# A change to a kernel

A Trainium2 kernel in raw Bass for eight cores. Each change is traced through the code before it is run; then its result is given, and at the end why.

## The inputs

From the reference program:

~~~python
D_MODEL = 1024
BATCH = 1
SEQ = 512
DEPTH = 1
DEC_BATCH = 8
DEC_SEQ = 1
PAST_LEN = 512
PAGE_SIZE = 128
HEAD_DIM = 64
HEADS_PER_GROUP = 4
DIL_GROUPS = ((128, 1), (512, 4), (2048, 16))
N_ATT_GROUPS = len(DIL_GROUPS)
ATT_WIDTH = N_ATT_GROUPS * HEADS_PER_GROUP * HEAD_DIM
ATT_OUT = HEADS_PER_GROUP * HEAD_DIM
QBLOCK = 128
POOL_WINDOWS = (2, 4, 8, 16)
N_POOL_GROUPS = len(POOL_WINDOWS)
POOL_WIDTH = D_MODEL // 2
POOL_GROUP = POOL_WIDTH // N_POOL_GROUPS
POOL_BUF = max(POOL_WINDOWS) - 1
SSM_WIDTH = D_MODEL // 2
SSM_GROUP_CH = 16
SSM_GROUPS = SSM_WIDTH // SSM_GROUP_CH
SSM_STATE = 64
N_BRANCH = 3
IN_COLS = 3 * ATT_WIDTH + POOL_WIDTH + SSM_WIDTH + N_BRANCH * D_MODEL
SPLIT_POINTS = (ATT_WIDTH, 2 * ATT_WIDTH, 3 * ATT_WIDTH,
                3 * ATT_WIDTH + POOL_WIDTH, 3 * ATT_WIDTH + POOL_WIDTH + SSM_WIDTH)
D_FF = ((8 * D_MODEL + 3 * 256 - 1) // (3 * 256)) * 256
ALPHA = (2 * DEPTH) ** 0.25
BETA = (8 * DEPTH) ** -0.25
LN_EPS = 1e-5
~~~

The reference program's inputs, by name, type and shape, before any split over the cores:

~~~text
x_prompt: float32 [1, 512, 1024]
x_sample: float32 [8, 1, 1024]
cache_k_w128: float32 [1, 8, 128, 4, 64]
cache_v_w128: float32 [1, 8, 128, 4, 64]
cache_k_w512: float32 [1, 8, 512, 4, 64]
cache_v_w512: float32 [1, 8, 512, 4, 64]
cache_k_w2048: float32 [1, 8, 512, 4, 64]
cache_v_w2048: float32 [1, 8, 512, 4, 64]
state_pool: float32 [1, 8, 15, 512]
state_ssm_re: float32 [1, 8, 32, 64]
state_ssm_im: float32 [1, 8, 32, 64]
w_in: float32 [1, 1024, 6400]
pool_w: float32 [1, 4, 128, 128]
pool_scale: float32 [1, 512]
ssm_lambda_re: float32 [1, 32, 64]
ssm_lambda_im: float32 [1, 32, 64]
ssm_b_re: float32 [1, 32, 64, 16]
ssm_b_im: float32 [1, 32, 64, 16]
ssm_c_re: float32 [1, 32, 16, 64]
ssm_c_im: float32 [1, 32, 16, 64]
ssm_d: float32 [1, 512]
ssm_log_step: float32 [1, 32]
ssm_w_glu: float32 [1, 512, 512]
w_br_att: float32 [1, 256, 1024]
w_br_pool: float32 [1, 512, 1024]
w_br_ssm: float32 [1, 512, 1024]
w_out: float32 [1, 1024, 1024]
ln1_g: float32 [1, 1024]
ln1_b: float32 [1, 1024]
ffn_w_gate: float32 [1, 1024, 2816]
ffn_w_up: float32 [1, 1024, 2816]
ffn_w_down: float32 [1, 2816, 1024]
ln2_g: float32 [1, 1024]
ln2_b: float32 [1, 1024]
~~~

## The kernel

This version passes the check below. Parts that the changes do not touch are left out, as marked.

~~~python
import math
from contextlib import ExitStack
import numpy as np
import concourse.bass as bass
from concourse import mybir
F32 = mybir.dt.float32
I32 = mybir.dt.int32
ALU = mybir.AluOpType
ACT = mybir.ActivationFunctionType
AX = mybir.AxisListType
P = 128
CORES = 8
D = 1024
SEQ, DEC = 512, 8
KD = D // P
FF = 2816
KF = FF // P
N_GROUPS, HEADS, E = 3, 4, 64
WINDOWS = (128, 512, 2048)
DILATION = (1, 4, 16)
PAST = 512
POOL_W = (2, 4, 8, 16)
PBUF = 15
MIX = 512
ATT = N_GROUPS * HEADS * E
COL_K, COL_V, COL_POOL, COL_SSM, COL_GATE = ATT, 2 * ATT, 3 * ATT, 3 * ATT + MIX, 3 * ATT + 2 * MIX
CH = 8
OWN = SEQ // CH
T = OWN + 1
COLS = SEQ + 1
PARTNER0, OWN0 = SEQ - 2 * OWN, SEQ - OWN
W1 = 2 * OWN + 1
SPLIT = 256
ALPHA = 2.0 ** 0.25
EPS = 1e-5
BIG = 1e30
ROUND = 1.5 * 2.0 ** 23
SLOPE = [[2.0 ** (-8.0 * (HEADS * g + h + 1) / 12) for h in range(HEADS)] for g in range(N_GROUPS)]
KEYS = SEQ + 2 * OWN + OWN
HALF_COLS, QUART = D // 2, D // 4
WIDE = HALF_COLS + QUART
PAIRS = 16
DKEYS = (P, P, PAST // DILATION[2])
DK = sum(DKEYS)
DCOLS = DK + N_GROUPS
TILES = 4
QUAD = P // TILES
KORDER = (0, 4, 1, 5, 2, 6, 3, 7)
FFW = 512
N_FF = -(-FF // FFW)
def group_table():
# ... lines 52 to 55 left out
    out += [("K1", KD, [(win, COL_K + 256 + P * h) for h in range(2)]),
# ... lines 57 to 59 left out
            ("POOL", KD, [(win, COL_POOL + P * g) for g in range(4)])]
    for b, name in ((0, "GA"), (1, "GP"), (2, "GS")):
        out += [(name, KD, [(win, COL_GATE + D * b + P * o) for o in range(8)])]
    for name, w, k in (("BP", "w_br_pool", 4), ("GLU", "ssm_w_glu", 4), ("BA", "w_br_att", 2), ("BS", "w_br_ssm", 4), ("OUT", "w_out", KD)):
# ... lines 64 to 69 left out
GROUPS = group_table()
INDEX = {name: n for n, (name, _, _) in enumerate(GROUPS)}
BLOCKS_OF = {name: k * len(panels) for name, k, panels in GROUPS}
FIRST = {}
for _name, _, _ in GROUPS:
    FIRST[_name] = sum(BLOCKS_OF[n] for n in FIRST)
N_BLOCKS = sum(BLOCKS_OF.values())
CHUNK = 16
N_CHUNKS = N_BLOCKS // CHUNK
assert N_BLOCKS % CHUNK == 0
IN_HALVES = ("Q", "KV2", "GLU")
ROWS = {name: (k, len(panels)) for name, k, panels in GROUPS
        if name in ("GA", "GP", "GS", "BP", "BS", "BA", "OUT", "DN") or name[:2] == "FF"}
TAKEN = {"GA": 6, "GP": 6, "GS": 6}
TAKEN.update({f"FF{i}": 6 for i in range(N_FF)})
TAKEN["DN"] = 18
def k_order(name):
    return KORDER if name == "OUT" or name[:2] == "FF" else tuple(range(ROWS[name][0]))
PANELS, PANEL_OF_CHUNK, TILED_CHUNK, LAST_TILED = {}, {}, {}, {}
TAKEN_CHUNK, LAST_TAKEN = {}, {}
_whole = _halves = 0
for _name, _k, _panels in GROUPS:
    if _name in ROWS:
        assert FIRST[_name] % CHUNK == 0 and BLOCKS_OF[_name] % CHUNK == 0
        for _c in range(FIRST[_name] // CHUNK, (FIRST[_name] + BLOCKS_OF[_name]) // CHUNK):
            TILED_CHUNK[_c] = 1 + max([0, *TILED_CHUNK.values(), *LAST_TILED.values()])
            if _c < (FIRST[_name] + TAKEN.get(_name, 0) * len(_panels)) / CHUNK:
                LAST_TAKEN[_name] = TAKEN_CHUNK[_c] = len(TAKEN_CHUNK) + 1
        if _name == "DN":
            TILED_CHUNK[_c] += 1
        LAST_TILED[_name] = TILED_CHUNK[_c] + (_name in TAKEN and _name != "DN")
    else:
        for _j in range(len(_panels)):
            _whole, _halves = _whole + (_name not in IN_HALVES), _halves + (_name in IN_HALVES)
            for _b in range(_k):
                PANEL_OF_CHUNK[(FIRST[_name] + _j * _k + _b) // CHUNK] = (_whole, _halves)
        PANELS[_name] = (0, _halves) if _name in IN_HALVES else (_whole, 0)
VEC = {}
for _name, _n in (("ln1_g", 8), ("ln1_b", 8), ("ln2_g", 8), ("ln2_b", 8), ("pool_scale", 4), ("ssm_d", 4), ("lam_re", 16),
                  ("lam_im", 16), ("log_step", 16), ("h0_re", 16), ("h0_im", 16), ("rfix", 8)):
    _at = sum(s.stop - s.start for s in VEC.values())
    VEC[_name] = slice(_at, _at + _n)
N_VEC = sum(s.stop - s.start for s in VEC.values())
X_PIECES = 2
X_BLOCKS = KD // X_PIECES
IDLE = {"start": 6, "m": 4, "x1": 4}
AFTER = {"K00": [("bt", 0)], "K01": [("v", 0), ("bt", 1)], "V00": [("v", 1), ("bt", 2)], "K1": [("v", 2)], "Q": [("bt", 3)],
         "KV2": [("v", 3), ("vtok",)], "POOL": [("scores", 0)]}
INSIDE = {("GA", 3): [("scores", 1)], ("GA", 7): [("turn", 0)], ("GP", 3): [("turn", 1), ("dscores",)], ("GP", 7): [("y",)],
          ("GS", 1): [("dturn",)], ("GS", 2): [("pm",)], ("GS", 4): [("pv",)]}
TAKEN_SIDE = {name: n % 2 for n, name in enumerate(TAKEN)}
RING0 = FREE0 = 7
AREAS = {"u": (9, 1), "x": (14, 2), "early": (21, 4)}
LATE_CONSTANTS = 45
def chunk_slots():
    free, slots, n = list(range(RING0)), [], RING0
    starts = {first: count for first, count in AREAS.values()}
    for i in range(N_CHUNKS):
        if i in starts:
            free = list(range(n, n + starts[i])) + free
            n += starts[i]
        slots.append(free.pop(0))
        free.append(slots[-1])
    return slots
def build(nc, io):
    ctx = ExitStack()
    with ctx:
        place = [((nc.sbuf_base + 31) // 32) * 32]
        def region(size):
            where = place[0]
            place[0] += (size + 31) // 32 * 32
            return where
        def at(name, shape, dt=F32, offset=None):
            where = region(4 * int(np.prod(shape[1:]))) if offset is None else offset
            return nc.alloc_sbuf_tensor_at(name, shape, dt, offset=where)
        class Area:
            def __init__(self, size):
                self.start, self.next, self.end = region(size), 0, size
            def at(self, name, shape, dt=F32):
                t = at(name, shape, dt, self.start + self.next)
                self.next += (4 * int(np.prod(shape[1:])) + 31) // 32 * 32
                assert self.next <= self.end, (name, self.next)
                return t
        class Over:
            def __init__(self, start, end):
                self.next, self.end = start, end
            def at(self, name, shape):
                t = at(name, shape, F32, self.next)
                self.next += (4 * int(np.prod(shape[1:])) + 31) // 32 * 32
                assert self.next <= self.end, (name, self.next)
                return t
        ring_slots = [at(f"ring{n}", [P, CHUNK * P]) for n in range(RING0)]
        vec = at("vec", [P, N_VEC])
        ones = at("ones", [P, P])
        small = at("small", [P, 32])
        tg = at("tg", [P, 3, WIDE])
        stat = at("stat", [P, 2, 6])
        rstat = at("rstat", [P, 2, TILES, 6])
        mv = at("mv", [P, 2, 2])
        std_t = at("std_t", [P, 2])
        rstd = at("rstd", [P, 2])
        eye2 = at("eye2", [P, P])
        same = at("same", [P, 2, P])
        mask = at("mask", [P, 2, TILES])
        k_out = tg[:, 2, 0:6 * T].rearrange("p (o t) -> p o t", o=6)
        upool = at("upool", [P, 4, T])
        diff = at("diff", [P, 4, T])
        yp = at("yp", [P, 4, T])
        gel = at("gel", [P, 4, T])
        gtmp = at("gtmp", [P, 4, T])
        both_y = region(4 * 6 * T + 32)
        ys = at("ys", [P, 4, T], F32, both_y)
        ya = at("ya", [P, 2, T], F32, both_y + 4 * 4 * T + 16)
        v_out = at("v_out", [P, 6, T], F32, both_y)
        hfin = at("hfin", [P, 2, PAIRS, 2])
        dsc = at("dsc", [HEADS, DCOLS])
        dbias = at("dbias", [HEADS, DCOLS])
        ring_places = []
        def ring_area(name, where):
            ring_places.extend(where + 4 * CHUNK * P * n for n in range(AREAS[name][1]))
            return where
        u_ssm = at("u_ssm", [P, 4, CH, T], F32, ring_area("u", region(4 * 4 * CH * T)))
        x_t = at("x", [P, KD, COLS], F32, ring_area("x", region(4 * KD * COLS)))
        x = x_t[:, :, :]
        x_own = at("x_own", [P, KD, 5, T])
        u_own = at("u_own", [P, 4, T])
        early = Area(49 * 1024)
        ring_area("early", early.start)
        tail = Over(early.start + 4 * CHUNK * P * AREAS["early"][1], early.start + early.end)
        acc = tail.at("acc", [P, 2, 2 * HALF_COLS])
        g2, b2 = tail.at("g2", [P, WIDE]), tail.at("b2", [P, WIDE])
        ring_slots += [nc.alloc_sbuf_tensor_at(f"ring{RING0 + n}", [P, CHUNK * P], F32, offset=where) for n, where in enumerate(ring_places)]
        par = early.at("par", [P, 34, PAIRS])
        bb = early.at("bb", [P, 2, PAIRS, 16])
        t1 = early.at("t1", [P, 1024])
        t2 = early.at("t2", [P, 1024])
        rot = early.at("rot", [P, 6, 2, PAIRS])
        e = early.at("e", [P, 2, PAIRS, OWN])
        bps = [early.at(f"bp{n}", [P, 2, 4, 16, CH]) for n in range(2)]
        bt = early.at("bt", [P, 2, 4, P])
        ust = [early.at(f"ust{n}", [P, 8, T]) for n in range(4)]
        vsb = early.at("vsb", [P, 4, 2 * T])
        wrot = early.at("wrot", [P, 2, 4, OWN])
        grot = early.at("grot", [P, 2, 4, OWN])
        decay = early.at("decay", [P, 4, OWN])
        hd = early.at("hd", [P, 2, PAIRS])
        cw = at("cw", [P, 2, PAIRS, 32])
        hst = at("hst", [P, 4, 2, 4, T])
        xbar = x_own[:, :, 1:5, :].rearrange("p k g t -> p g k t")
        poolw = at("poolw", [P, 4, P])
        spool = at("spool", [PBUF, MIX])
        sel = at("sel", [PBUF, 4, T])
        ident = at("ident", [P, P])
        q_t = at("q_t", [P, 6, T])
        att = Area(41 * 1024)
        k0, v0 = att.at("k0", [P, 2, COLS]), att.at("v0", [P, 2, COLS])
        k1, v1 = att.at("k1", [P, 2, W1]), att.at("v1", [P, 2, W1])
        k2, v2 = att.at("k2", [P, 2, T]), att.at("v2", [P, 2, T])
        v_tok = att.at("v_tok", [P, 6, 2 * P])
        bias = att.at("bias", [P, 2, KEYS])
        sc = att.at("sc", [P, 2, KEYS])
        pt = att.at("pt", [P, 2, 6 * P])
        kc = att.at("kc", [P, 2, DCOLS])
        cv = att.at("cv", [P, 3, 2 * P])
        qbd = att.at("qbd", [P, N_GROUPS, 2, HEADS])
        vd = att.at("vd", [P, 2, N_GROUPS])
        ptd = att.at("ptd", [P, 3, HEADS])
        late = Over(att.start, att.start + att.end)
        z, wide, m = (late.at(n, [P, WIDE]) for n in ("z", "wide", "m"))
        m_t = late.at("m_t", [P, KD, T])
        xh = late.at("xh", [P, WIDE])
        x1_t = late.at("x1_t", [P, KD, T])
        f_t = late.at("f_t", [P, KF, T])
        yout = late.at("yout", [P, WIDE])
        again = Over(att.start, att.start + 3 * 4 * WIDE)
        ft, fa, fo = (again.at(n, [P, 2, 3 * P]) for n in ("ft", "fa", "fo"))
        assert place[0] <= nc.sbuf_usable_end, place[0]
        ps = ctx.enter_context(nc.psum_tensor("ps", [P, 8, 512], F32))
        sems = {}
        def sem(name):
            if name not in sems:
                sems[name] = ctx.enter_context(nc.semaphore(name))
            return sems[name]
# ... lines 253 to 255 left out
        def wait_tiles(engine, n):
            for q in range(TILES):
                engine.wait_ge(tile_done[q], n)
        def wait_panels(engine, count):
            whole, halves = count
            if whole:
                engine.wait_ge(panel_done, whole)
            if halves:
                for g in range(2):
                    engine.wait_ge(half_done[g], halves)
        def wait_group(engine, name):
            if name in ROWS:
                wait_tiles(engine, LAST_TILED[name])
            else:
                wait_panels(engine, PANELS[name])
        def slot_of(name):
            return INDEX[name] % 2
        def wait_drained(engine, name):
            engine.wait_ge(drained[slot_of(name)], INDEX[name] // 2 + 1)
        def bank(name, n=0):
            return ps[:, 2 * slot_of(name) + n, :]
        def narrow(name, panels, width=T, first=0):
            return bank(name)[:, first:first + panels * width].rearrange("p (o t) -> p o t", o=panels)
        def both_banks(name, width=WIDE):
            return ps[:, 2 * slot_of(name):2 * slot_of(name) + 2, :].rearrange("p b c -> p (b c)")[:, 0:width]
        slots = chunk_slots()
        users = {}
        for i, n in enumerate(slots):
            users.setdefault(n, []).append(i)
        own = x_own[:, :, 0, :]
        def ff_part(name, up):
            if name == f"FF{N_FF - 1}":
                both = ps[:, 2 * slot_of(name):2 * slot_of(name) + 2, 0:2 * P]
                return both[:, :, P * up:P * up + P]
            return both_banks(name).rearrange("p (a s c) -> p a s c", a=3, s=2)[:, :, up, :]
        block = ctx.enter_context(nc.Block())
        @block.sync
        def _(sp):
            def weights(i):
                turn = users[slots[i]].index(i)
                if turn:
                    before = users[slots[i]][turn - 1]
                    if before in TILED_CHUNK:
                        wait_tiles(sp, TILED_CHUNK[before])
                        if before in TAKEN_CHUNK:
                            sp.wait_ge(sem("taken_done"), TAKEN_CHUNK[before])
                    else:
                        wait_panels(sp, PANEL_OF_CHUNK[before])
                elif i == AREAS["u"][0]:
                    for ct in range(4):
                        sp.wait_ge(sem(f"stacked{ct}"), 16 * 8)
                elif i == AREAS["x"][0]:
                    wait_group(sp, "V1")
                    sp.wait_ge(sem("xbar_done"), 1)
                    sp.wait_ge(sem("own_done"), 1)
                elif i == AREAS["early"][0]:
                    sp.wait_ge(sem("h_done"), 4)
                if i == LATE_CONSTANTS:
                    for t, src in ((g2, "g2"), (b2, "b2")):
                        sp.dma_start(t[:, :], io[src]).then_inc(sem("gb_in"), 16)
                sp.dma_start(ring_slots[slots[i]][:, :], io["stream"][i]).then_inc(sem(f"chunk_in{slots[i]}"), 16)
            def stack(ct):
                wait_drained(sp, f"U{ct}")
                sp.wait_ge(sem("stack_zeros"), 1)
                for g in range(8):
                    sp.dma_start(ust[ct][:, g, :], u_ssm[16 * g:16 * g + 16, ct, :, :]).then_inc(sem(f"stacked{ct}"), 16)
            sp.dma_start(vec[:, :], io["vec"]).then_inc(sem("vec_in"), 16)
            weights(0)
            for n in range(X_PIECES):
                sp.dma_start(x[:, X_BLOCKS * n:X_BLOCKS * n + X_BLOCKS, :], io["x"][n]).then_inc(sem(f"x_in{n}"), 16)
            for i in range(1, FREE0):
                weights(i)
            stack(0)
            stack(1)
            weights(FREE0)
            stack(2)
            stack(3)
            for i in range(FREE0 + 1, N_CHUNKS):
                weights(i)
            for n in range(3):
# ... lines 336 to 343 left out
        def _(pool):
            count = [0]
            tt = nc.gpsimd.tensor_tensor
            def link(ins):
                count[0] += 1
                ins.then_inc(sem("pool_seq"), 1)
                pool.wait_ge(sem("pool_seq"), count[0])
            nc.gpsimd.memset(ones[:, :], 1.0)
            nc.gpsimd.memset(small[:, 0:1], EPS)
# ... lines 353 to 377 left out
        def _(pe):
            mm = nc.tensor.matmul
            def tr(out, in_):
                n = in_.partition_size()
                return nc.tensor.transpose(out, in_, ident[0:n, 0:n])
            def moves(name, j, k):
                if name[0] == "U" or name[:2] in ("K0", "V0"):
                    return [(x[:, k, 0:SPLIT], bank(name)[:, 0:SPLIT]), (x[:, k, SPLIT:COLS], bank(name, 1)[:, 0:COLS - SPLIT])]
                if name in ("K1", "V1"):
                    return [(x[:, k, PARTNER0:COLS], bank(name)[:, W1 * j:W1 * j + W1])]
                if name == "POOL":
                    out = bank(name, j // 2)[:, 2 * T * (j % 2):2 * T * (j % 2) + 2 * T]
                    return [(x_own[:, k, 0:j + 2:j + 1, :], out.rearrange("p (n t) -> p n t", n=2))]
                col = gel[:, k, :] if name == "GLU" else own[:, k, :]
                return [(col, bank(name)[:, T * j:T * j + T])]
            def start_group(name):
                n = INDEX[name]
                if n >= 2:
                    pe.wait_ge(drained[n % 2], n // 2)
            def gemm(name, blocks, panels):
                start_group(name)
                for j in range(panels):
                    for k in range(blocks):
                        b = FIRST[name] + j * blocks + k
                        i = b // CHUNK
                        if b % CHUNK == 0:
                            pe.wait_ge(sem(f"chunk_in{slots[i]}"), 16 * (users[slots[i]].index(i) + 1))
                        if name == "U0" and k % X_BLOCKS == 0:
                            pe.wait_ge(sem(f"x_in{k // X_BLOCKS}"), 16)
# ... lines 407 to 422 left out
            def tiled(name):
# ... lines 424 to 435 left out
                for i, k in enumerate(order):
                    b = FIRST[name] + i * panels
                    c = b // CHUNK
                    if b % CHUNK == 0:
                        pe.wait_ge(sem(f"chunk_in{slots[c]}"), 16 * (users[slots[c]].index(c) + 1))
                    if name == "OUT" and i % 4 == 0:
                        pe.wait_ge(sem("mt_act"), 1)
# ... lines 443 to 473 left out
            def residual(name, src):
                for k in range(KD):
                    for g in range(2):
                        q = 2 * (k // 4) + g
                        mm(bank(name)[QUAD * q:QUAD * q + QUAD, P * (k % 4):P * (k % 4) + P], src[:, k, QUAD * g:QUAD * g + QUAD], eye2[:, :],
                           start=k % 4 == 0, stop=False, skip_group_check=True)
                for k in range(KD):
                    q = k // 2
                    mm(bank(name, 1)[QUAD * q:QUAD * q + QUAD, P * (k % 2):P * (k % 2) + P], src[:, k, T - QUAD:T], eye2[:, :],
                       start=k % 2 == 0, stop=False, skip_group_check=True)
            def turn_m():
                pe.wait_ge(sem("m_done"), 1)
                for b in range(2):
                    ins = tr(ps[:, 5, P * b:P * b + P], m[:, HALF_COLS + P * b:HALF_COLS + P * b + P])
                ins.then_inc(sem("m_turned"), 1)
                for n, c in enumerate((4, 6)):
                    pe.wait_ge(sem("m_done"), n + 2)
                    for b in range(2):
                        ins = tr(ps[:, c, P * b:P * b + P], m[:, 2 * P * n + P * b:2 * P * n + P * b + P])
                    ins.then_inc(sem("m_turned"), 1)
            def turn_x():
                pe.wait_ge(sem("xh_done"), 1)
                for b in range(2):
                    ins = tr(ps[:, 5, P * b:P * b + P], xh[:, HALF_COLS + P * b:HALF_COLS + P * b + P])
                ins.then_inc(sem("x_turned"), 1)
                pe.wait_ge(sem("xh_done"), 2)
                for b, c in ((0, 4), (1, 6)):
                    tr(ps[:, c, 0:P], xh[:, P * b:P * b + P]).then_inc(sem("x_turned"), 1)
                wait_drained(pe, "OUT")
                tr(ps[:, 7, 0:P], xh[:, 2 * P:3 * P]).then_inc(sem("x_turned"), 1)
                pe.wait_ge(sem("x1_dve"), 1)
                tr(ps[:, 5, 0:P], xh[:, 3 * P:4 * P]).then_inc(sem("x_turned"), 1)
            def turn_f(i):
                wait_drained(pe, f"FF{i}")
                if i >= 2:
                    pe.wait_ge(sem("ft_done"), i - 1)
                c = 6 + i % 2
                for b in range(3 if i < N_FF - 1 else 2):
                    ins = tr(ps[:, c, P * b:P * b + P], fo[:, i % 2, P * b:P * b + P])
                ins.then_inc(sem("f_turned"), 1)
            def stats(n):
                pe.wait_ge(sem("same_in"), 32)
                pe.wait_ge(sem("stat_done"), n + 1)
                for kind, groups in ((0, 2), (1, TILES)):
                    ins = mm(ps[:, 5, 256 + 32 * kind:256 + 32 * kind + 6 * groups], same[:, kind, :],
                             rstat[:, kind, 0:groups, :].rearrange("p j s -> p (j s)"), start=True, stop=True)
                ins.then_inc(sem("stat_spread"), 1)
            def turn_b(ct):
                pe.wait_ge(sem("powers_done"), ct + 1)
                pe.wait_ge(sem("ident_in"), 16)
                if ct:
                    pe.wait_ge(sem("bt_copied"), ct)
                for n in range(2):
                    for q in range(4):
                        ins = tr(ps[:, 6 + n, P * q:P * q + P], bps[ct % 2][:, n, q, :, :].rearrange("p c s -> p (c s)"))
                ins.then_inc(sem("bt_turned"), 1)
# ... lines 530 to 554 left out
            def scores(hc):
                if hc == 0:
                    pe.wait_ge(sem("vtok_copied"), 1)
                    wait_drained(pe, "KV2")
                    wait_drained(pe, "Q")
                else:
                    pe.wait_ge(sem("scored"), hc)
                for h in range(2):
                    r = slice(64 * h, 64 * h + 64)
                    mm(ps[r, 7, 0:SEQ], q_t[r, hc, 0:OWN], k0[r, hc, 0:SEQ], start=True, stop=True)
                    mm(ps[r, 6, 0:2 * OWN], q_t[r, 2 + hc, 0:OWN], k1[r, hc, 0:2 * OWN], start=True, stop=True)
                    ins = mm(ps[r, 6, 2 * OWN:3 * OWN], q_t[r, 4 + hc, 0:OWN], k2[r, hc, 0:OWN], start=True, stop=True)
                ins.then_inc(sem("s_formed"), 1)
            def turn(hc):
                pe.wait_ge(sem("p_normed"), hc + 1)
                if hc == 0:
                    pe.wait_ge(sem("vtok_copied"), 1)
                else:
                    pe.wait_ge(sem("pt_copied"), hc)
                for kt in range(6):
                    n = OWN if kt == 5 else P
                    ins = tr(ps[0:n, 4 + kt // 4, P * (kt % 4):P * (kt % 4) + P], sc[:, hc, P * kt:P * kt + n])
                ins.then_inc(sem("p_turned"), 1)
            def decode_scores():
                pe.wait_ge(sem("scored"), 2)
                pe.wait_ge(sem("dec_ready"), 1)
                pe.wait_ge(sem("kc_in"), 16)
                c0 = 0
                for g in range(N_GROUPS):
                    for c, n in ((c0, DKEYS[g]), (DK + g, 1)):
                        for hc in range(2):
                            ins = mm(ps[0:HEADS, 6, c:c + n], qbd[:, g, hc, :], kc[:, hc, c:c + n], start=hc == 0, stop=hc == 1)
                    c0 += DKEYS[g]
                ins.then_inc(sem("ds_formed"), 1)
            def decode_turn():
                pe.wait_ge(sem("dp_normed"), 1)
                for kt in range(3):
                    n = P if kt < 2 else DCOLS - 2 * P
                    tr(ps[0:n, 7, HEADS * kt:HEADS * kt + HEADS], dsc[:, P * kt:P * kt + n])
                for hc in range(2):
                    ins = mm(ps[32:32 + N_GROUPS, 7, P + P * hc:2 * P + P * hc], vd[:, hc, :], ident[:, :], start=True, stop=True)
                ins.then_inc(sem("dp_turned"), 1)
            def ssm_out():
                pe.wait_ge(sem("dmax_done"), 1)
                pe.wait_ge(sem("h_done"), 4)
                for ct in range(4):
                    for n in range(2):
                        for q in range(4):
                            ins = mm(ps[32 * q:32 * q + 32, 6, T * ct:T * ct + T], cw[:, n, 4 * ct + q, :], hst[:, ct, n, q, :],
                                     start=n == 0, stop=n == 1)
                            if ct == 3 and n == 1:
                                ins.then_inc(sem("y_formed"), 1)
# ... lines 607 to 625 left out
            def pool_map():
                pe.wait_ge(sem("pt_copied"), 2)
                wait_drained(pe, "POOL")
                pe.wait_ge(sem("poolw_in"), 16)
                for g in range(4):
                    ins = mm(ps[:, 5, T * g:T * g + T], poolw[:, g, :], diff[:, g, :], start=True, stop=True)
                ins.then_inc(sem("pm_formed"), 1)
            def keep_warm(n):
                pe.wait_ge(sem("ones_set"), 1)
                for _ in range(n):
                    mm(ps[:, 6, 0:4 * T], ones[:, :], x_own[:, 0, 0:4, :].rearrange("p g t -> p (g t)"), start=True, stop=True)
            def warm_up():
                pe.wait_ge(sem("ones_set"), 1)
                for _ in range(IDLE["start"]):
                    mm(ps[:, 6, 0:P], ones[:, :], ones[:, :], start=True, stop=True)
# ... lines 641 to 645 left out
            for name, blocks, panels in GROUPS:
# ... lines 647 to 659 left out
                else:
                    gemm(name, blocks, len(panels))
                for s in AFTER.get(name, []):
                    todo[s[0]](*s[1:])
            stats(1)
        @block.scalar
        def _(act):
            A = nc.scalar.activation
            def load(dst, src, name):
                act.dma_start(dst, src).then_inc(sem(name), 16)
# ... lines 670 to 692 left out
            def drain(name):
# ... lines 694 to 700 left out
                    A(u_ssm[:, n, CH - 1, OWN:T], bank(name, 1)[:, COLS - SPLIT - 1:COLS - SPLIT], ACT.Copy)
                    A(u_own[:, n, :], bank(name, 1)[:, OWN0 - SPLIT:COLS - SPLIT], ACT.Copy).then_inc(done, 1)
                elif name[:2] in ("K0", "V0"):
                    dst, n = {"K": k0, "V": v0}[name[0]], int(name[-1])
                    A(dst[:, n, 0:SPLIT], bank(name)[:, 0:SPLIT], ACT.Copy)
                    A(dst[:, n, SPLIT:COLS], bank(name, 1)[:, 0:COLS - SPLIT], ACT.Copy).then_inc(done, 1)
                elif name in ("K1", "V1"):
                    A((k1 if name == "K1" else v1)[:, :, :], narrow(name, 2, W1), ACT.Copy).then_inc(done, 1)
                elif name == "KV2":
                    A(k2[:, :, :], narrow(name, 2), ACT.Copy)
                    A(v2[:, :, :], narrow(name, 2, T, 2 * T), ACT.Copy).then_inc(done, 1)
                elif name == "Q":
                    A(q_t[:, :, :], narrow(name, 6), ACT.Copy).then_inc(done, 1)
                elif name == "POOL":
                    both = ps[:, 2 * slot_of(name):2 * slot_of(name) + 2, 0:4 * T].rearrange("p b (g w) -> p b g w", g=2)
                    A(upool[:, :, :].rearrange("p (b g) t -> p b g t", g=2), both[:, :, :, 0:T], ACT.Copy)
                    A(diff[:, :, :].rearrange("p (b g) t -> p b g t", g=2), both[:, :, :, T:2 * T], ACT.Copy).then_inc(done, 1)
                elif name[0] == "G" and name != "GLU":
                    A(tg[:, "APS".index(name[1]), :], both_banks(name), ACT.Tanh, scale=0.5).then_inc(done, 1)
                elif name == "GLU":
                    A(gtmp[:, :, :], narrow(name, 4), ACT.Tanh, scale=0.25).then_inc(done, 1)
            def bt_copy(ct):
                act.wait_ge(sem("bt_turned"), ct + 1)
                if ct:
                    for g in range(2):
                        act.wait_ge(sem(f"v_formed{g}"), ct)
                A(bt[:, :, :, :].rearrange("p n q s -> p n (q s)"), ps[:, 6:8, :], ACT.Copy).then_inc(sem("bt_copied"), 1)
            def v_copy(ct):
                for g in range(2):
                    act.wait_ge(sem(f"v_formed{g}"), ct + 1)
                if ct:
                    act.wait_ge(sem("v_used"), ct)
                A(vsb[:, :, :].rearrange("p (b q) c -> p b (q c)", b=2), ps[:, 4:6, 0:4 * T], ACT.Copy).then_inc(sem("v_copied"), 1)
            def vtok_copy():
                act.wait_ge(sem("vtok_turned"), 1)
                A(v_tok[:, 0:4, :].rearrange("p (b k) c -> p b (k c)", b=2), ps[:, 4:6, :], ACT.Copy)
                A(v_tok[:, 4, :], ps[:, 6, 0:2 * P], ACT.Copy)
                A(v_tok[0:OWN, 5, :], ps[0:OWN, 6, 2 * P:4 * P], ACT.Copy).then_inc(sem("vtok_copied"), 1)
            def exp(hc):
                act.wait_ge(sem("max_done"), hc + 1)
                A(sc[:, hc, :], sc[:, hc, :], ACT.Exp, bias=small[:, 4 + hc:5 + hc], scale=E ** -0.5,
                  accum_out=small[:, 8 + hc:9 + hc]).then_inc(sem("exp_done"), 1)
            def turned(hc):
                act.wait_ge(sem("p_turned"), hc + 1)
                A(pt[:, hc, 0:4 * P], ps[:, 4, :], ACT.Copy)
                A(pt[:, hc, 4 * P:5 * P], ps[:, 5, 0:P], ACT.Copy)
                A(pt[0:OWN, hc, 5 * P:6 * P], ps[0:OWN, 5, P:2 * P], ACT.Copy).then_inc(sem("pt_copied"), 1)
            def decode_exp():
                act.wait_ge(sem("dmax_done"), 1)
                A(dsc[:, :], dsc[:, :], ACT.Exp, bias=small[0:HEADS, 12:13], scale=E ** -0.5,
                  accum_out=small[0:HEADS, 13:14]).then_inc(sem("dexp_done"), 1)
            def decode_turned():
                act.wait_ge(sem("dp_turned"), 1)
                n = DCOLS - 2 * P
                A(ptd[:, 0:2, :], ps[:, 7, 0:2 * HEADS].rearrange("p (k h) -> p k h", k=2), ACT.Copy)
                A(ptd[0:n, 2, :], ps[0:n, 7, 2 * HEADS:3 * HEADS], ACT.Copy)
                A(cv[32:32 + N_GROUPS, 2, :], ps[32:32 + N_GROUPS, 7, P:3 * P], ACT.Copy).then_inc(sem("dp_copied"), 1)
            def ya_copy():
                act.wait_ge(sem("pv_formed"), 2)
                act.wait_ge(sem("kv_sent"), 32)
                A(ya[:, :, :], ps[:, 4, 0:2 * T].rearrange("p (o t) -> p o t", o=2), ACT.Copy).then_inc(sem("ya_done"), 1)
            def gelu():
                act.wait_ge(sem("gel_in"), 1)
                A(gtmp[:, :, :], gtmp[:, :, :], ACT.Tanh, scale=math.sqrt(2 / math.pi)).then_inc(sem("gel_tanh"), 1)
            def std(n):
                A(small[:, 16:17], small[:, 0:1], ACT.Sqrt)
                act.wait_ge(sem("var_done"), n + 1)
                A(std_t[:, :], mv[:, :, 1], ACT.Sqrt, bias=small[:, 0:1]).then_inc(sem("std_done"), 1)
            def m_copy():
                act.wait_ge(sem("m_turned"), 2)
                A(m_t[:, :, 0:OWN].rearrange("p (h b) t -> p b h t", h=2)[:, 0:2],
                  ps[:, 4, 0:2 * P].rearrange("p (b h t) -> p b h t", b=2, h=2), ACT.Copy).then_inc(sem("mt_act"), 1)
            def x1_copy():
                for b, c in ((0, 4), (2, 7)):
                    act.wait_ge(sem("x_turned"), b + 2)
                    for h in range(2):
                        k = 4 * h + b
                        g, s = (vec[:, VEC[f"ln1_{v}"]][:, k:k + 1] for v in "gb")
                        ins = A(x1_t[:, k, 0:OWN], ps[:, c, OWN * h:OWN * h + OWN], ACT.Identity, bias=s, scale=g)
                    ins.then_inc(sem("x1_act"), 1)
            def f_tanh(i):
                name = f"FF{i}"
                wait_group(act, name)
                if i >= 2:
                    wait_drained(act, f"FF{i - 2}")
                src = ff_part(name, 0)
                dst = ft[:, i % 2, 0:src.shape[1] * P].rearrange("p (a c) -> p a c", c=P)
                A(dst, src, ACT.Tanh, scale=0.5).then_inc(sem("f_tanh"), 1)
# ... lines 789 to 800 left out
            def send_kv():
                for n, name in enumerate(("out_k", "out_v")):
                    act.wait_ge(sem("kv_packed"), n + 1)
                    act.dma_start(io[name], (k_out, v_out)[n][:, :, :]).then_inc(sem("kv_sent"), 16)
            def send_rest():
                wait_drained(act, "POOL")
                act.dma_start(io["out_pool"], upool[:, :, :]).then_inc(sem("pool_sent"), 16)
                act.wait_ge(sem("h_done"), 4)
                act.dma_start(io["out_h"], hfin[:, :, :, :]).then_inc(sem("h_sent"), 16)
            for step in ("U0", (loads, 0), "U1", (loads, 1), "U2", (loads, 2), "U3", (loads, 3), "K00", (bt_copy, 0), "K01", (v_copy, 0),
                         (bt_copy, 1), "V00", (v_copy, 1), (bt_copy, 2), "V01", "K1", (v_copy, 2), "V1", "Q", (bt_copy, 3), "KV2", (v_copy, 3),
                         (vtok_copy,), "POOL", (exp, 0), (exp, 1), "GA", (send_kv,), (turned, 0), (turned, 1), (decode_exp,),
                         "GP", (gelu,), (send_rest,), (decode_turned,), (ya_copy,), "GS", "GLU"):
                if isinstance(step, str):
# ... lines 815 to 825 left out
            std(1)
            act.wait_ge(sem("kv_sent"), 32)
            act.wait_ge(sem("pool_sent"), 16)
            act.wait_ge(sem("h_sent"), 16)
        @block.vector
        def _(dve):
            V = nc.vector
            count = [0]
            told = {}
            def link(ins):
                count[0] += 1
                ins.then_inc(sem("dve_seq"), 1)
                dve.wait_ge(sem("dve_seq"), count[0])
            def tell(ins, name):
                told[name] = told.get(name, 0) + 1
                ins.then_inc(sem(name), 1)
                dve.wait_ge(sem(name), told[name])
            def cmul(out_r, out_i, a, s_r, s_i, conj, u, w, part):
                tt = V.tensor_tensor
                tt(u, a, s_r, ALU.mult)
                link(tt(w, a, s_i, ALU.mult))
                tt(out_r, part(u, 0), part(w, 1), ALU.add if conj else ALU.subtract)
                link(tt(out_i, part(u, 1), part(w, 0), ALU.subtract if conj else ALU.add))
            LR, LI, ST, MAG, RED, RHALF, SIN, SHALF = range(8)
            (TMP, TMP2, TMP3, COS, CFR, CFI, LBR, LBI, L2R, L2I, L4R, L4I, L8R, L8I, PR, PI, A8, TH, KI, NUM, NUM2,
             W1_, W2_, W3_, W4_) = range(8, 33)
            def v(n):
                return par[:, n, :]
            def cmul_par(out, a, b, conj):
                s_r, s_i = (v(b + n).unsqueeze(1).broadcast_to([P, 2, PAIRS]) for n in range(2))
                cmul(v(out), v(out + 1), par[:, a:a + 2, :], s_r, s_i, conj, par[:, W1_:W1_ + 2, :], par[:, W3_:W3_ + 2, :],
                     lambda x, n: x[:, n, :])
            def tt(out, a, b, op):
                link(V.tensor_tensor(v(out), v(a), v(b), op))
            def unit_square():
                both = par[:, PR:PR + 2, :]
                V.tensor_tensor(par[:, TMP:TMP + 2, :], both, both, ALU.mult)
                tt(TMP3, PR, PI, ALU.mult)
                V.tensor_tensor(v(PR), v(TMP), v(TMP2), ALU.subtract)
                link(V.tensor_scalar(v(PI), v(TMP3), 2.0, None, ALU.mult))
                link(V.tensor_tensor(par[:, TMP:TMP + 2, :], both, both, ALU.mult))
                tt(TMP, TMP, TMP2, ALU.add)
                link(V.tensor_scalar(v(TMP), v(TMP), -0.5, 1.5, ALU.mult, ALU.add))
                link(V.tensor_tensor(both, both, v(TMP).unsqueeze(1).broadcast_to([P, 2, PAIRS]), ALU.mult))
            def params():
                def ts(out, a, s1, s2, o1, o2):
                    link(V.tensor_scalar(v(out), v(a), s1, s2, o1, o2))
                def stt(out, a, s, b, o1, o2):
                    link(V.scalar_tensor_tensor(v(out), v(a), s, v(b), o1, o2))
                def exp(out, a):
                    ts(a, a, -87.0, 88.0, ALU.max, ALU.min)
                    ts(TMP, a, math.log2(math.e), ROUND, ALU.mult, ALU.add)
                    ts(TMP, TMP, -ROUND, None, ALU.add, ALU.bypass)
                    stt(TMP2, TMP, -0.693359375, a, ALU.mult, ALU.add)
                    stt(TMP2, TMP, 2.12194440e-4, TMP2, ALU.mult, ALU.add)
                    ts(TMP3, TMP2, 1 / 5040.0, None, ALU.mult, ALU.bypass)
                    for d in (720.0, 120.0, 24.0, 6.0, 2.0, 1.0):
                        stt(TMP3, TMP3, 1 / d, TMP2, ALU.add, ALU.mult)
                    link(V.tensor_scalar(v(KI).bitcast(I32), v(TMP), 127.0, 2.0 ** 23, ALU.add, ALU.mult))
                    stt(out, TMP3, 1.0, KI, ALU.add, ALU.mult)
# ... lines 886 to 942 left out
            def rotations():
                for k in range(6):
                    link(V.tensor_copy(rot[:, k, :, :], par[:, PR:PR + 2, :]))
                    if k < 5:
                        unit_square()
# ... lines 948 to 960 left out
            def scan(ct):
                aq = slice(4 * ct, 4 * ct + 4)
                link(V.tensor_copy(decay[:, :, :], par[:, A8, aq].unsqueeze(2).broadcast_to([P, 4, OWN])))
                link(V.memset(decay[:, :, 0:1], 0.0))
                dve.wait_ge(sem("v_copied"), ct + 1)
                w1, w2 = (x[:, 0:8 * OWN].rearrange("p (n q c) -> p n q c", n=2, q=4) for x in (t1, t2))
                e_r, e_i = (e[:, n, aq, :].unsqueeze(1).broadcast_to([P, 2, 4, OWN]) for n in range(2))
                both = vsb[:, :, :].rearrange("p q (n c) -> p n q c", n=2)
                h = hst[:, ct]
                V.tensor_tensor(h[:, :, :, OWN:T], hd[:, :, aq].unsqueeze(3), both[:, :, :, OWN:T], ALU.add)
                cmul(wrot[:, 0], wrot[:, 1], both[:, :, :, 0:OWN], e_r, e_i, True, w1, w2, lambda x, n: x[:, n])
                for n in range(2):
                    ins = V.tensor_tensor_scan(grot[:, n].rearrange("p q c -> p (q c)"), decay[:, :, :].rearrange("p q c -> p (q c)"),
                                               wrot[:, n].rearrange("p q c -> p (q c)"), 0.0, ALU.mult, ALU.add)
                tell(ins, "v_used")
                cmul(h[:, 0, :, 0:OWN], h[:, 1, :, 0:OWN], grot[:, :, :, :], e_r, e_i, False, w1, w2, lambda x, n: x[:, n])
                tell(V.tensor_copy(hfin[:, :, aq, :], h[:, :, :, OWN - 1:T]), "h_done")
            def scores(hc):
                dve.wait_ge(sem("s_formed"), hc + 1)
                V.tensor_tensor(sc[:, hc, 0:SEQ], ps[:, 7, :], bias[:, hc, 0:SEQ], ALU.add)
                tell(V.tensor_tensor(sc[:, hc, SEQ:KEYS], ps[:, 6, 0:KEYS - SEQ], bias[:, hc, SEQ:KEYS], ALU.add), "scored")
                link(V.reduce_max(small[:, 2 + hc:3 + hc], sc[:, hc, :], AX.X))
                tell(V.tensor_scalar(small[:, 4 + hc:5 + hc], small[:, 2 + hc:3 + hc], -E ** -0.5, None, ALU.mult), "max_done")
            def normalise(hc):
                dve.wait_ge(sem("exp_done"), hc + 1)
                link(V.reciprocal(small[:, 6 + hc:7 + hc], small[:, 8 + hc:9 + hc]))
                tell(V.tensor_scalar(sc[:, hc, :], sc[:, hc, :], small[:, 6 + hc:7 + hc], None, ALU.mult), "p_normed")
            def decode():
                r = slice(0, HEADS)
                dve.wait_ge(sem("ds_formed"), 1)
                link(V.tensor_tensor(dsc[:, :], ps[r, 6, 0:DCOLS], dbias[:, :], ALU.add))
                link(V.reduce_max(small[r, 11:12], dsc[:, :], AX.X))
                tell(V.tensor_scalar(small[r, 12:13], small[r, 11:12], -E ** -0.5, None, ALU.mult), "dmax_done")
                dve.wait_ge(sem("dexp_done"), 1)
                link(V.reciprocal(small[r, 14:15], small[r, 13:14]))
                tell(V.tensor_scalar(dsc[:, :], dsc[:, :], small[r, 14:15], None, ALU.mult), "dp_normed")
            def gelu():
                dve.wait_ge(sem("y_formed"), TILES)
                for ct in range(4):
                    c = VEC["ssm_d"].start + ct
                    ins = V.scalar_tensor_tensor(gel[:, ct, :], u_own[:, ct, :], vec[:, c:c + 1], ps[:, 6, T * ct:T * ct + T],
                                                 ALU.mult, ALU.add)
                link(ins)
                link(V.tensor_tensor(gtmp[:, :, :], gel[:, :, :], gel[:, :, :], ALU.mult))
                link(V.tensor_scalar(gtmp[:, :, :], gtmp[:, :, :], 0.044715, 1.0, ALU.mult, ALU.add))
                tell(V.tensor_tensor(gtmp[:, :, :], gtmp[:, :, :], gel[:, :, :], ALU.mult), "gel_in")
                dve.wait_ge(sem("gel_tanh"), 1)
                tell(V.scalar_tensor_tensor(gel[:, :, :], gtmp[:, :, :], 1.0, gel[:, :, :], ALU.add, ALU.mult), "gel_done")
            def pool_scale():
                dve.wait_ge(sem("pm_formed"), 1)
                s = vec[:, VEC["pool_scale"]].unsqueeze(2).broadcast_to([P, 4, T])
                V.tensor_tensor(yp[:, :, :], ps[:, 5, 0:4 * T].rearrange("p (o t) -> p o t", o=4), s, ALU.mult).then_inc(sem("yp_done"), 1)
            def glu():
                wait_drained(dve, "GLU")
                tell(V.scalar_tensor_tensor(ys[:, :, :], gtmp[:, :, :], 1.0, gel[:, :, :], ALU.add, ALU.mult), "ys_done")
            def branch(name):
                wait_group(dve, name)
                n = "APS".index(name[1])
                wait_drained(dve, ("GA", "GP", "GS")[n])
                done = drained[slot_of(name)]
                if name == "BP":
                    dve.wait_ge(sem("pv_formed"), 2)
                    dve.wait_ge(sem("kv_sent"), 32)
                    V.scalar_tensor_tensor(z[:, :], tg[:, n, :], 1.0, both_banks(name), ALU.add, ALU.mult).then_inc(done, 1)
                    wait_drained(dve, name)
                if name == "BA":
                    V.scalar_tensor_tensor(wide[:, :], tg[:, n, :], 1.0, both_banks(name), ALU.add, ALU.mult).then_inc(done, 1)
                    wait_drained(dve, name)
                    link(V.tensor_tensor(z[:, :], wide[:, :], z[:, :], ALU.add))
                if name == "BS":
                    for i, part in enumerate(PARTS):
                        ins = V.scalar_tensor_tensor(wide[:, part], tg[:, n, part], 1.0, both_banks(name)[:, part], ALU.add, ALU.mult)
                        if i < 2:
                            link(ins)
# ... lines 1035 to 1038 left out
            PARTS = (slice(HALF_COLS, WIDE), slice(0, QUART), slice(QUART, HALF_COLS))
            def decode_column(ready, src, dst):
                dve.wait_ge(sem(ready), 1)
                view = src.rearrange("p (b q r) -> p q b r", b=2, q=TILES)[:, :, :, QUAD - 1]
                return view, dst[:, :, T - 1].rearrange("p (q b) -> p q b", q=TILES)
            def m_copy():
                view, dst = decode_column("m_turned", ps[:, 5, 0:2 * P], m_t)
                V.tensor_copy(dst, view).then_inc(sem("mt_dve"), 1)
                dve.wait_ge(sem("m_turned"), 3)
                V.tensor_copy(m_t[:, :, 0:OWN].rearrange("p (h b) t -> p b h t", h=2)[:, 2:4],
                              ps[:, 6, 0:2 * P].rearrange("p (b h t) -> p b h t", b=2, h=2)).then_inc(sem("mt_dve"), 1)
            def moments(n, name):
                dve.wait_ge(sem("same_in"), 32)
                wait_group(dve, name)
                V.bn_stats(stat[:, 0, :], bank(name)[:, 0:HALF_COLS])
                link(V.bn_stats(stat[:, 1, :], bank(name, 1)[:, 0:QUART]))
                tell(V.tensor_tensor(rstat[:, :, :, :], stat[:, :, :].unsqueeze(2).broadcast_to([P, 2, TILES, 6]),
                                     mask[:, :, :].unsqueeze(3).broadcast_to([P, 2, TILES, 6]), ALU.mult), "stat_done")
                dve.wait_ge(sem("stat_spread"), n + 1)
                V.bn_aggr(mv[:, 0, :], ps[:, 5, 256:256 + 12])
                tell(V.bn_aggr(mv[:, 1, :], ps[:, 5, 288:288 + 24]), "var_done")
            def inverse(n):
                dve.wait_ge(sem("std_done"), n + 1)
                link(V.reciprocal(rstd[:, :], std_t[:, :]))
# ... lines 1063 to 1084 left out
            def swiglu(i):
                name = f"FF{i}"
                dve.wait_ge(sem("f_tanh"), i + 1)
                wait_group(dve, name)
                gate, up = ff_part(name, 0), ff_part(name, 1)
                a = gate.shape[1]
                t_, s_, o_ = (t[:, i % 2, 0:a * P].rearrange("p (a c) -> p a c", c=P) for t in (ft, fa, fo))
                link(V.scalar_tensor_tensor(s_, t_, 1.0, gate, ALU.add, ALU.mult))
                if i >= 2:
                    dve.wait_ge(sem("f_turned"), i - 1)
                V.tensor_tensor(o_, s_, up, ALU.mult).then_inc(drained[slot_of(name)], 1)
            def take(name, first, last):
                blocks, panels = ROWS[name]
                n, side, src = P * panels, TAKEN_SIDE[name], {"D": f_t, "F": x1_t, "G": own}[name[0]]
                if name == "GA":
                    dve.wait_ge(sem("own_done"), 1)
                for i, k in list(enumerate(k_order(name)))[first:last]:
                    b = FIRST[name] + i * panels
                    c = b // CHUNK
                    if b % CHUNK == 0 or i == first:
                        dve.wait_ge(sem(f"chunk_in{slots[c]}"), 16 * (users[slots[c]].index(c) + 1))
                    if name == "DN" and k % 4 == 0:
                        dve.wait_ge(sem("ft_done"), k // 4 + 1)
                    w = ring_slots[slots[c]][:, P * (b % CHUNK):P * (b % CHUNK) + n]
                    out, token = acc[:, side, 0:n], src[:, k, T - 1:T]
                    if i == 0:
                        older = list(TAKEN).index(name) - 2
                        if older >= 0:
                            wait_group(dve, list(TAKEN)[older])
                        ins = V.tensor_scalar(out, w, token, None, ALU.mult)
                    else:
                        ins = V.scalar_tensor_tensor(out, w, token, out, ALU.mult, ALU.add)
                    if (b + panels) % CHUNK == 0 or i == TAKEN[name] - 1:
                        tell(ins, "taken_done")
                    else:
# ... lines 1120 to 1134 left out
                def step(s):
                    c = P * (s % 4) + OWN * (s // 4)
                    return x[:, :, c:c + OWN]
                def total(g, w=slice(0, OWN)):
                    return xbar[:, g, :, w]
# ... lines 1140 to 1212 left out
        at = 0
# ... lines 1214 to 1232 left out
def build_program(nc):
    shapes = {"stream": [N_CHUNKS, P, CHUNK * P], "x": [X_PIECES, P, X_BLOCKS, COLS], "vec": [P, N_VEC], "b": [P, 2, PAIRS, 16],
              "c": [P, 2, PAIRS, 32], "ident": [P, P], "spool": [PBUF, MIX], "sel": [PBUF, 4, T],
              "poolw": [P, 4, P], "bias": [P, 2, KEYS], "dbias": [HEADS, DCOLS], "kc": [P, 2, DK], "cv": [P, 3, 2 * P],
              "same": [P, 2, P], "mask": [P, 2, TILES], "g2": [P, WIDE], "b2": [P, WIDE]}
    outs = {"out_k": [P, 6, T], "out_v": [P, 6, T], "out_pool": [P, 4, T], "out_h": [P, 2, PAIRS, 2], "out_y": [P, HALF_COLS],
            "out_yd": [TILES, QUART]}
    io = {n: nc.dram_tensor(n, s, F32, kind="ExternalInput").ap() for n, s in shapes.items()}
    io.update({n: nc.dram_tensor(n, s, F32, kind="ExternalOutput").ap() for n, s in outs.items()})
    build(nc, io)
def by_feature(a, rows=P):
    a = np.asarray(a)
    if a.ndim == 1:
        return a.reshape(-1, rows).T
    return a.T.reshape(-1, rows, a.shape[0]).transpose(1, 0, 2)
# ... lines 1248 to 1253 left out
    def pairs(s):
        return np.asarray(s).reshape(PAIRS, P).T
# ... lines 1256 to 1270 left out
    keys, values = [], np.zeros((P, 3, 2 * P), np.float32)
# ... lines 1272 to 1281 left out
def weight_stream(a):
    blocks = []
    for name, k, panels in GROUPS:
        if name in ROWS:
            by_panel = [a[w][0][:, c:c + P].reshape(k, 1, P, P) for w, c in panels]
            blocks.append(np.concatenate(by_panel, axis=1)[list(k_order(name))].reshape(-1, P, P))
        else:
            for w, c in panels:
                blocks.append(a[w][0][:, c:c + P].reshape(k, P, P))
    s = np.concatenate(blocks).reshape(N_CHUNKS, CHUNK, P, P)
    return np.ascontiguousarray(s.transpose(0, 2, 1, 3).reshape(N_CHUNKS, P, CHUNK * P))
# ... lines 1293 to 1300 left out
    def joined(name):
        return np.stack([r.results[c][name] for c in range(CORES)])
    def tokens(t):
        t = t.transpose(3, 0, 2, 1).reshape(T, CORES, -1)
        return t[:OWN].reshape(SEQ, -1), t[OWN]
# ... lines 1306 to 1323 left out
~~~

## The check

Each version is built for the chip and then run in the instruction-level simulator with its race detector on. The run must end, and the outputs must be finite and agree with the reference within bounds. A version can fail by a data race, a semaphore race, a deadlock, NaN or inf, wrong values, a read of memory that it has not written, or a refusal by the build. The simulator fills memory that was never written with NaN and refuses most reads of bytes that still belong to an earlier tile. The race detector takes semaphore waits and drains, with what follows from them, as order. Queue order serves between TensorE's matmuls and transposes, except in the row-tile case below; on another engine it does not order a compute instruction's write after an earlier compute instruction's read, whatever the distance. It also counts as data races, when nothing orders them, two engines on one PSUM bank and 32-partition quadrant, reads included; two matmuls from different row tiles of one tiling mode into one bank and quadrant; and two Pool instructions in which different Q7 cores both read or both write the same 16 partitions, the cores being counted from each operand's start partition. A wait on an engine's compute instruction covers its earlier compute instructions. Most reads of SBUF or PSUM bytes last written under another tensor's name are refused, padding included.

## Change 1, to the kernel above

~~~diff
--- before.py
+++ after.py
@@ -118,8 +118,10 @@
 INSIDE = {("GA", 3): [("scores", 1)], ("GA", 7): [("turn", 0)], ("GP", 3): [("turn", 1), ("dscores",)], ("GP", 7): [("y",)],
           ("GS", 1): [("dturn",)], ("GS", 2): [("pm",)], ("GS", 4): [("pv",)]}
 TAKEN_SIDE = {name: n % 2 for n, name in enumerate(TAKEN)}
-RING0 = FREE0 = 7
-AREAS = {"u": (9, 1), "x": (14, 2), "early": (21, 4)}
+RING0 = 7
+BRIEF = {"tg": 7, "sc": 8}
+FREE0 = RING0 + len(BRIEF)
+AREAS = {"u": (9, 1), "x": (15, 2), "early": (21, 4)}
 LATE_CONSTANTS = 45
 def chunk_slots():
     free, slots, n = list(range(RING0)), [], RING0
@@ -128,9 +130,13 @@
         if i in starts:
             free = list(range(n, n + starts[i])) + free
             n += starts[i]
-        slots.append(free.pop(0))
-        free.append(slots[-1])
+        if i in BRIEF.values():
+            slots.append(BRIEF_SLOT + list(BRIEF.values()).index(i))
+        else:
+            slots.append(free.pop(0))
+            free.append(slots[-1])
     return slots
+BRIEF_SLOT = RING0 + sum(count for _, count in AREAS.values())
 def build(nc, io):
     ctx = ExitStack()
     with ctx:
@@ -162,7 +168,8 @@
         vec = at("vec", [P, N_VEC])
         ones = at("ones", [P, P])
         small = at("small", [P, 32])
-        tg = at("tg", [P, 3, WIDE])
+        tg_place = region(4 * 3 * WIDE)
+        tg = at("tg", [P, 3, WIDE], F32, tg_place)
         stat = at("stat", [P, 2, 6])
         rstat = at("rstat", [P, 2, TILES, 6])
         mv = at("mv", [P, 2, 2])
@@ -171,12 +178,13 @@
         eye2 = at("eye2", [P, P])
         same = at("same", [P, 2, P])
         mask = at("mask", [P, 2, TILES])
-        k_out = tg[:, 2, 0:6 * T].rearrange("p (o t) -> p o t", o=6)
         upool = at("upool", [P, 4, T])
         diff = at("diff", [P, 4, T])
         yp = at("yp", [P, 4, T])
-        gel = at("gel", [P, 4, T])
-        gtmp = at("gtmp", [P, 4, T])
+        both_gel = region(4 * 8 * T + 32)
+        gel = at("gel", [P, 4, T], F32, both_gel)
+        gtmp = at("gtmp", [P, 4, T], F32, both_gel + 4 * 4 * T + 16)
+        k_out = at("k_out", [P, 6, T], F32, both_gel)
         both_y = region(4 * 6 * T + 32)
         ys = at("ys", [P, 4, T], F32, both_y)
         ya = at("ya", [P, 2, T], F32, both_y + 4 * 4 * T + 16)
@@ -227,8 +235,11 @@
         k2, v2 = att.at("k2", [P, 2, T]), att.at("v2", [P, 2, T])
         v_tok = att.at("v_tok", [P, 6, 2 * P])
         bias = att.at("bias", [P, 2, KEYS])
+        sc_place = att.start + att.next
         sc = att.at("sc", [P, 2, KEYS])
         pt = att.at("pt", [P, 2, 6 * P])
+        ring_slots += [nc.alloc_sbuf_tensor_at(f"brief_{name}", [P, CHUNK * P], F32, offset=where)
+                       for name, where in (("tg", tg_place), ("sc", sc_place))]
         kc = att.at("kc", [P, 2, DCOLS])
         cv = att.at("cv", [P, 3, 2 * P])
         qbd = att.at("qbd", [P, N_GROUPS, 2, HEADS])
@@ -716,6 +727,8 @@
                     A(upool[:, :, :].rearrange("p (b g) t -> p b g t", g=2), both[:, :, :, 0:T], ACT.Copy)
                     A(diff[:, :, :].rearrange("p (b g) t -> p b g t", g=2), both[:, :, :, T:2 * T], ACT.Copy).then_inc(done, 1)
                 elif name[0] == "G" and name != "GLU":
+                    if name == "GA":
+                        wait_panels(act, PANEL_OF_CHUNK[BRIEF["tg"]])
                     A(tg[:, "APS".index(name[1]), :], both_banks(name), ACT.Tanh, scale=0.5).then_inc(done, 1)
                 elif name == "GLU":
                     A(gtmp[:, :, :], narrow(name, 4), ACT.Tanh, scale=0.25).then_inc(done, 1)
@@ -976,6 +989,8 @@
                 cmul(h[:, 0, :, 0:OWN], h[:, 1, :, 0:OWN], grot[:, :, :, :], e_r, e_i, False, w1, w2, lambda x, n: x[:, n])
                 tell(V.tensor_copy(hfin[:, :, aq, :], h[:, :, :, OWN - 1:T]), "h_done")
             def scores(hc):
+                if hc == 0:
+                    wait_panels(dve, PANEL_OF_CHUNK[BRIEF["sc"]])
                 dve.wait_ge(sem("s_formed"), hc + 1)
                 V.tensor_tensor(sc[:, hc, 0:SEQ], ps[:, 7, :], bias[:, hc, 0:SEQ], ALU.add)
                 tell(V.tensor_tensor(sc[:, hc, SEQ:KEYS], ps[:, 6, 0:KEYS - SEQ], bias[:, hc, SEQ:KEYS], ALU.add), "scored")
@@ -996,6 +1011,7 @@
                 tell(V.tensor_scalar(dsc[:, :], dsc[:, :], small[r, 14:15], None, ALU.mult), "dp_normed")
             def gelu():
                 dve.wait_ge(sem("y_formed"), TILES)
+                dve.wait_ge(sem("kv_sent"), 32)
                 for ct in range(4):
                     c = VEC["ssm_d"].start + ct
                     ins = V.scalar_tensor_tensor(gel[:, ct, :], u_own[:, ct, :], vec[:, c:c + 1], ps[:, 6, T * ct:T * ct + T],
~~~

### Trace

1. The diff, hunk by hunk.
 - Constants: `RING0 = 7`, `BRIEF = {"tg": 7, "sc": 8}`, `FREE0 = RING0 + len(BRIEF)`, and the "x" area starts at chunk 15 instead of 14.
 - `chunk_slots`: chunks 7 and 8 take slots from `BRIEF_SLOT` on and are not returned to `free`.
 - SBUF: `tg` gets a recorded address; `gel` and `gtmp` share one region; `k_out` moves from `tg` onto that region as its own tensor.
 - SBUF: `brief_tg` and `brief_sc` are laid over `tg` and over `sc` plus part of `pt`.
 - ACT: drain of "GA" waits for the panels of chunk 7.
 - DVE: `scores(0)` waits for the panels of chunk 8; `gelu` waits for `kv_sent` 32.

2. Slot numbers. `AREAS` counts are 1 + 2 + 4 = 7, so `BRIEF_SLOT` = 14. In `build`, `ring_slots` holds 7 ring tensors, then 7 from `ring_places` (indices 7 to 13), then the two brief tensors (14 and 15). The `+=` for the brief pair comes after the one for `ring_places`, so the indices agree. By hand: chunks 0..6 take slots 0..6; chunk 7 takes 14; chunk 8 takes 15. At chunk 9, `free = list(range(7, 8)) + free` gives [7, 0, 1, ...], so chunk 9 takes slot 7. Chunk 10 takes 0, chunk 14 takes 4. At chunk 15, slots 8 and 9 go to the front; chunk 15 takes 8 and chunk 16 takes 9. At chunk 21, slots 10 to 13 are added. The numbering closes.

3. Do the overlays fit? A ring tensor is 16·128·4 = 8192 bytes. `tg` is 4·3·768 = 9216 bytes, so `brief_tg` lies inside it. `sc` is 2·704·4 = 5632 bytes and `pt` is 2·768·4 = 6144, adjacent, 11776 together; `brief_sc` covers all of `sc` and 2560 bytes of `pt`. `sc_place = att.start + att.next` is read just before `att.at("sc", ...)`, so it is that tensor's address. Fits.

4. Does the `gel`/`gtmp` region grow or overlap itself? 4·4·65 = 1040 bytes per tensor. `gtmp` begins at 1040 + 16 = 1056 and ends at 2096, inside 4·8·65 + 32 = 2112. `k_out` is 6·65·4 = 1560 bytes, also inside. Two separate regions of 1056 were 2112 before, so total space is unchanged.

5. Is `k_out` still being sent when `gel` is written? `send_kv` issues the two output DMAs, each adding 16 to `kv_sent`. `gelu` now has `dve.wait_ge(sem("kv_sent"), 32)` ahead of its first write of `gel`; 32 means both DMAs completed, and by the Trainium skill's page "DMA: Bandwidth & Descriptors" only the full count of a DMA says that its data landed. `gtmp` is written by DVE after that in the same function. That access is closed by the new wait. ACT's `send_kv` stands before `(gelu,)` in its step list, so this wait alone makes no cycle there.

6. Which matmuls read the brief slots? `gemm` is partly left out, but it prints `pe.wait_ge(sem(f"chunk_in{slots[i]}"), 16 * (users[slots[i]].index(i) + 1))`: slots 14 and 15 have one user each, so the wait is 16 and one DMA meets it. The group table is partly left out, so the exact group of chunks 7 and 8 is not fixed here; `PANEL_OF_CHUNK` is indexed with 7 and 8, which requires them to belong to untiled groups. The printed ACT order U, K0, V0, K1, V1, Q gives 32 + 32 + 16 + 16 = 96 blocks before Q if those groups follow that order, which puts chunks 7 and 8 in Q. The panel waits then cover reads that come before the scores and the gates.

7. Now the SP queue, where `FREE0` is used. The printed order is:
 `for i in range(1, FREE0): weights(i)`, then `stack(0)`, `stack(1)`, `weights(FREE0)`, `stack(2)`, `stack(3)`, then `for i in range(FREE0 + 1, N_CHUNKS)`.
 With `FREE0` = 9 this reads: weights 1 to 8, stack 0, stack 1, weights(9), stack 2, stack 3, weights 10 onwards. Before the change it was weights 1 to 6, stacks 0 and 1, weights(7), stacks 2 and 3, weights(8), weights(9).

8. Weights 1 to 8: every slot (1..6, 14, 15) is on its first turn, `turn` = 0, and none of 1..8 equals 9, 15 or 21, so none of them waits. `stack(0)` and `stack(1)` wait for `drained` of U0 and U1 and for `stack_zeros`, then issue eight DMAs each, bringing `stacked0` and `stacked1` to 128. Nothing in the diff stops these.

9. Question: what does weights(9) wait for, now that it precedes the last two stacks? `users[7]` begins with 9, so `turn` = 0 and the first branch is skipped. `AREAS["u"][0]` is still 9, so `elif i == AREAS["u"][0]` is taken:
 `for ct in range(4): sp.wait_ge(sem(f"stacked{ct}"), 16 * 8)`.
 For `ct` = 0 and 1 the count 128 arrives. For `ct` = 2 the wait needs `stacked2` at 128.

10. Who increments `stacked2`? The printed increment is in `stack(ct)`: `sp.dma_start(ust[ct][:, g, :], ...).then_inc(sem(f"stacked{ct}"), 16)`, eight times, 8·16 = 128, exactly the full count. `stack(2)` is called on SP after `weights(FREE0)`, that is, after weights(9). SP issues its stream in program order, and a semaphore wait holds the issuing sequencer, so `stack(2)` is never reached. Could an unseen line supply the count? The eight DMAs of `stack(2)` already make up the whole 128, and an extra source would let the original wait pass before the data of `u_ssm` had been read; no printed line adds any. The wait in SP is on a later instruction of SP itself.

11. Does that depend on schedule? No other engine's timing enters: SP waits for an increment that only its own later instructions give. Chunks 9 and up are never loaded, and PE stops at `chunk_in7`, if not earlier at whatever needs `ust[2]`; the waiting line of `spread` is left out. The earlier code escaped because weights(7) took slot 7 with `i` = 7, which is not the start of any area.

12. Remaining places, briefly. The move of "x" to 15 keeps its waits on V1, `xbar_done` and `own_done`, and chunk 16 stands behind chunk 15 in the queue. Chunks 7 and 8 are written without a wait over `tg`, `sc` and `pt`; no printed line writes those bytes earlier, and the printed writers `scores` and the GA drain come after the new waits. `pt` is written by `turned` only after scores and `exp`, so it follows the wait on chunk 8 too. No earlier failure appears there.

13. Weighing: steps 2 to 6 and 12 leave the overlays sound on the printed lines. Step 10 gives a self-wait on SP that is certain on every schedule: weights(9) waits for `stacked2` and `stacked3`, which only the following `stack(2)` and `stack(3)` raise. The forecast is a deadlock.

Verdict before the run: it deadlocks (chance of passing: 2 in 100).

### Result

The version deadlocked.

~~~text
DeadlockException: Deadlock detected!
simulate(): machine quiescent with 29 timeline(s) still parked — deadlock:
  core 0 I-185: parked on SemWait { wait: SyncWait { sync_type: semaphore, id: 124, ant_name: Some("stacked2"), wait_mode: sem_ge_imm, wait_value: Some(128), wait_reg: None }, receive_overhead_ns: 0 }
  core 0 I-2152: parked on SemWait { wait: SyncWait { sync_type: semaphore, id: 149, ant_name: Some("v_formed0"), wait_mode: sem_ge_imm, wait_value: Some(3), wait_reg: None }, receive_overhead_ns: 4 }
  core 0 I-2783: parked on SemWait { wait: SyncWait { sync_type: semaphore, id: 151, ant_name: Some("v_copied"), wait_mode: sem_ge_imm, wait_value: Some(3), wait_reg: None }, receive_overhead_ns: 7 }
[cut]
~~~

## Trying a fix

Steps 7 to 10 found this fault: with `FREE0` = 9, `weights(FREE0)` waits for `stacked2` at 128, the name and value at which I-185 is parked, before `stack(2)` can raise it. The printed parks on `v_formed0` and `v_copied` likely follow; the message is cut. A repair must issue all stacks before chunk 9.

~~~diff
--- before.py
+++ after.py
@@ -339,8 +339,7 @@
             stack(0)
             stack(1)
-            weights(FREE0)
             stack(2)
             stack(3)
-            for i in range(FREE0 + 1, N_CHUNKS):
+            for i in range(FREE0, N_CHUNKS):
                 weights(i)
             for n in range(3):
~~~

SP now issues all 32 stack DMAs before chunk 9, so each of the four waits for 128 can be met. Chunks 9 onwards are still issued once each, with the same slots and counts, and no space changes. The risk is a fault that the deadlock hid, in the unseen users of `tg`, `k_out` or `sc`, or in the later wait on `kv_sent`. The printed waits cover the overlays, so a pass is more likely. Chance of passing: 85 in 100.

The patched version passed the check.

The run confirms that issuing `stack(2)` and `stack(3)` before chunk 9 ends the deadlock; the patched version was not run on a chip. It cures the fault, keeps the overlays, and gives up issuing chunk 9 ahead of the last two stacks. "A repair must issue all stacks before chunk 9" is false: the wait belongs to the chunk that opens area "u", so its entry in `AREAS` is another place to mend.

## Why change 1 failed

The deciding rule is SP's program order in the code: a count that SP waits for cannot come from SP's own later instructions. The Trainium skill's DMA page adds that a semaphore wait happens on the issuing sequencer before dispatch. A chip would therefore hang too (not run).

Before the change, SP ran `weights(7)` between the stacks and reached `weights(9)` only after `stack(3)`.

The trace in hindsight. The forecast of a deadlock was right; steps 9 and 10 decided it.

Step 11 is false in "weights(7) took slot 7": in the earlier `chunk_slots`, chunks 0 to 6 use slots 0 to 6 and rotate back into `free`, so chunk 7 took slot 0 on its second turn and waited for the panels of chunk 0. Slot 7 went to chunk 9.

Step 6 placed chunks 7 and 8 in Q by an order partly left out. Step 11 left open where PE stops and named `spread`, a function that no printed line shows; the excerpt does not show the wait that guards PE's use of `ust[2]`. The overlays of steps 3 to 5 and 12 stand unchanged in the patched version, which passed, so the check accepts them.

To carry over. When a constant that places a load in one engine's issue sequence changes, work out which load lands at each printed call and whether any wait inside it needs counts that the same queue raises only later. Here the load that opens area "u" had to come after `stack(3)`.
